# A change to a kernel

A Trainium2 kernel in Tile. Each change is traced through the code before it is run; then its result is given, and at the end why.

## The inputs

From the reference program:

~~~python
D_MODEL = 1024
BATCH = 1
SEQ = 256
DEPTH = 2
DN_HEADS = 8
DN_HEAD_DIM = 128
DN_WIDTH = DN_HEADS * DN_HEAD_DIM
DN_CONV = 4
DN_CHUNK = 64
SWA_Q_HEADS = 16
SWA_KV_HEADS = 2
SWA_HEAD_DIM = 64
SWA_GROUP = SWA_Q_HEADS // SWA_KV_HEADS
SWA_WIDTH = SWA_Q_HEADS * SWA_HEAD_DIM
SWA_KV_WIDTH = SWA_KV_HEADS * SWA_HEAD_DIM
WINDOW = 128
SWA_BLOCK = 128
ROPE_THETA = 500000.0
ROPE_DIM = SWA_HEAD_DIM // 4
D_FF = 2816
FFN_CONV = 3
EPS = 1e-6
IN_SIZES = (3 * DN_WIDTH, DN_WIDTH, DN_HEADS, DN_HEADS, SWA_WIDTH, SWA_KV_WIDTH, SWA_KV_WIDTH, D_MODEL, D_MODEL)
IN_TOTAL = 4 * DN_WIDTH + 2 * DN_HEADS + SWA_WIDTH + 2 * SWA_KV_WIDTH + 2 * D_MODEL
kernel_name = "hybrid_gdn_swa_sink_convffn_adaln"
~~~

The reference program's inputs, by name, type and shape:

~~~text
x: float32 [1, 256, 1024]
c: float32 [1, 1024]
positions: int32 [1, 256]
w_ada: float32 [2, 1024, 6144]
b_ada: float32 [2, 6144]
norm_mix: float32 [2, 1024]
w_in: float32 [2, 1024, 7440]
dn_conv: float32 [2, 4, 3072]
dn_a_log: float32 [2, 8]
dn_dt_bias: float32 [2, 8]
dn_norm: float32 [2, 128]
w_dn_out: float32 [2, 1024, 1024]
swa_q_norm: float32 [2, 64]
swa_k_norm: float32 [2, 64]
swa_sinks: float32 [2, 16]
w_swa_out: float32 [2, 1024, 1024]
w_o: float32 [2, 1024, 1024]
norm_ffn: float32 [2, 1024]
w_up: float32 [2, 1024, 5632]
ffn_conv: float32 [2, 3, 2816]
ffn_conv_b: float32 [2, 2816]
w_down: float32 [2, 2816, 1024]
~~~

## The kernel

This version passes the check below.

~~~python
import numpy as np
import concourse.bass as bass
from concourse import mybir
F32 = mybir.dt.float32
F32R = mybir.dt.float32r
I32 = mybir.dt.int32
AF = mybir.ActivationFunctionType
ALU = mybir.AluOpType
AX = mybir.AxisListType
PSUM = bass.MemoryType.PSUM
P = 128
T = 256
D = 1024
KT = D // P
NL = 2
H = 8
FF = 2816
FT = FF // P
EPS = 1e-6
NEG = -1e30
NQ4 = 7
NCR = 3
CHAIN = "p s i 00 01 10 11 v"
ASOLVE = 4
ZPOS = (2, 4, 6, 8, 10, 11)
ATP = 0
GB0 = 0
AHEAD = 1000
HPC = 4000
ADC = 2
HPN = 20000
NG = 1
NU = 2
HPE = 30000
ALT = 3
HPV = 30000
HPZ = 3000
TL = (8, 0)
FIRST = ((0, 1, 2), (3, 4, 5), (6, 7), ())
PC = {}
_o = 0
for _n, _w in (("b_ada", 48), ("nmix", 8), ("nffn", 8), ("conv", 96), ("fconv", 66), ("fbias", 22),
               ("dnn", 1), ("alog", 8), ("dtb", 8), ("qn", 64), ("kn", 64), ("sink", 16)):
    PC[_n] = (_o, _o + _w)
    _o += _w
NPAR = _o
CC = {}
_o = 0
for _n, _w in (("ident", 128), ("ones_d", 1), ("ones_h", 1), ("triu", 128), ("tril1", 128),
               ("triu1", 128), ("bid", 8), ("blk", 4), ("nblk", 4), ("neven", 1), ("inv", 8), ("one", 1)):
    CC[_n] = (_o, _o + _w)
    _o += _w
NCST = _o
DSPLIT = ((0, 8), (8, 16), (16, 22))
TWO_PI = 6.283185307179586
def _consts():
    c = np.zeros((P, NCST), np.float32)
    def put(n, v):
        c[:, CC[n][0]:CC[n][1]] = v
    i = np.arange(P)
    r, q = i[:, None], i[None, :]
    put("ident", r == q)
    put("ones_d", 1.0 / D)
    put("ones_h", 1.0 / P)
    put("triu", r <= q)
    put("tril1", r > q)
    put("triu1", r < q)
    k8 = ((r // 8) % 4 == np.arange(4)[None, :]).astype(np.float32)
    put("blk", k8)
    put("nblk", -k8)
    put("neven", np.where((r // 16) % 2 == 0, -1.0, 0.0))
    put("bid", (i[:, None] % 8) == np.arange(8)[None, :])
    put("inv", np.power(np.float32(500000.0), -np.arange(8, dtype=np.float32) / np.float32(8))[None, :])
    put("one", 1.0)
    return c
def trunk(tc, xT, cvec, pos, wada, wsa, wbig, wdn, par, cst, out, dbg=None):
    nc = tc.nc
    V, A, G, PE = nc.vector, nc.scalar, nc.gpsimd, nc.tensor
    from contextlib import ExitStack
    es = ExitStack()
    def pool(name, bufs, **kw):
        return es.enter_context(tc.tile_pool(name=name, bufs=bufs, **kw))
    cp = pool("const", 1)
    rawp = pool("wraw", 5)
    whp = pool("wh", 4)
    wlp = pool("wl", 4)
    big = pool("big", 1)
    wk = pool("wk", 2)
    sm = pool("sm", 1)
    accp = pool("acc", 3, space=PSUM)
    dnp = pool("dnps", 3, space=PSUM)
    atp = pool("atps", 2, space=PSUM)
    def DBG(name, ap):
        if dbg is not None and name in dbg:
            if str(ap.dtype) == str(F32R):
                ap = ap.bitcast(F32)
            nc.scalar.dma_start(dbg[name], ap)
    def acc(w=T, name="acc"):
        return accp.tile([P, w], F32, name=name, tag="acc")
    def ps(shape, name="ps"):
        return dnp.tile([P] + list(shape), F32, name=name, tag="dn")
    def pat(shape, name="pat"):
        return atp.tile([P] + list(shape), F32, name=name, tag="at")
    def bd(ap, pos_, n):
        shp = list(ap.shape)
        shp[pos_] = n
        return ap.broadcast_to(shp)
    def bc(ap, pos_, n):
        return bd(ap.unsqueeze(pos_), pos_, n)
    def after(ins, other):
        tc.add_manual_dep(ins.ins, other.ins.name, mybir.DependencyInfo(
            mybir.DependencyClass.NoSync, mybir.DependencyReason.DATA), reason="order")
        return ins
    ct = cp.tile([P, NCST], F32, name="ct")
    pt = cp.tile([P, NL, NPAR], F32, name="pt")
    cact = cp.tile([P, D], F32, name="cact")
    x = cp.tile([P, KT, T], F32, name="x")
    post = cp.tile([P, 2], I32, name="post")
    with tc.high_priority(offset=2 * HPN):
        for i in range(4):
            nc.sync.dma_start(x[:, 2 * i:2 * i + 2], xT[:, 2 * i:2 * i + 2])
        nc.scalar.dma_start(post, pos)
        nc.scalar.dma_start(ct, cst)
        nc.sync.dma_start(cact, cvec)
        nc.sync.dma_start(pt, par)
    def C(n, lo=0, hi=None):
        a, b = CC[n]
        return ct[:, a + lo:(b if hi is None else a + hi)]
    def PR(l, n, lo=0, hi=None):
        a, b = PC[n]
        return pt[:, l, a + lo:(b if hi is None else a + hi)]
    plan = []
    for l in range(NL):
        lead = 4 if l else 0
        plan += [(wbig[l, i], 1024) for i in range(lead)]
        plan += [(wsa[l, i], 864) for i in range(12)]
        plan += [(wbig[l, i], 1024) for i in range(lead, 116)]
        plan += [(wdn[l, f][:, a * P:b * P], (b - a) * P) for f in range(8) for a, b in DSPLIT]
    got = {}
    state = {"n": 0}
    LOOK = 3
    def emit_chunk(i):
        src, n = plan[i]
        raw = rawp.tile([P, n], F32, name="raw", tag="raw")
        nc.sync.dma_start(raw, src)
        h = whp.tile([P, n], F32R, name="wH", tag="wH")
        lo = wlp.tile([P, n], F32R, name="wL", tag="wL")
        A.copy(h, raw)
        V.tensor_tensor(lo, raw, h.bitcast(F32), ALU.subtract)
        got[i] = (h, lo)
    nextc = {"i": 0}
    def weights():
        i = nextc["i"]
        nextc["i"] += 1
        while state["n"] < min(len(plan), i + 1 + LOOK):
            with tc.high_priority(offset=AHEAD):
                emit_chunk(state["n"])
            state["n"] += 1
        return got.pop(i)
    def mm3(o, wh, wl, ah, al, first, last):
        PE.matmul(o, wh, ah, start=first, stop=False)
        PE.matmul(o, wh, al, start=False, stop=False)
        PE.matmul(o, wl, ah, start=False, stop=last)
    def proj(ah, al, w=T, alt=False):
        wh, wl = weights()
        wh = wh.rearrange("p (k n) -> p k n", n=P)
        wl = wl.rearrange("p (k n) -> p k n", n=P)
        p_ = ps([w], name="acc2") if alt else acc(w)
        for kt in range(KT):
            mm3(p_, wh[:, kt], wl[:, kt], ah(kt), al(kt), kt == 0, kt == KT - 1)
        return p_
    mod = [cp.tile([P, 48], F32, name=f"mod{l}") for l in range(NL)]
    modp = [cp.tile([P, 48], F32, name=f"modp{l}") for l in range(NL)]
    A.activation(cact, cact, AF.Silu)
    def early():
        return big.tile([P, D], F32, name="early", tag="q4", bufs=NQ4)
    first = {}
    def ada_load(f):
        with tc.high_priority(offset=AHEAD):
            first[f] = early(), early()
            for g in (1, 0):
                nc.sync.dma_start(first[f][g], wada[0, g * 8 + f])
    def ada_first(f):
        with tc.high_priority(offset=HPN):
            for g in (1, 0):
                after(ada_dot(0, g * 8 + f, first[f][g]), nrm.last)
                ada_cols(0, g, f, f + 1)
    def ada_dot(l, f, raw):
        return V.scalar_tensor_tensor(raw, raw, 1.0, cact, op0=ALU.mult, op1=ALU.mult, accum_out=modp[l][:, f:f + 1])
    def ada_tile(l, f):
        raw = rawp.tile([P, D], F32, name="raw", tag="raw")
        nc.sync.dma_start(raw, wada[l, f])
        ada_dot(l, f, raw)
    a1 = [cp.tile([P, 8], F32, name=f"a1_{l}") for l in range(NL)]
    a2 = [cp.tile([P, 8], F32, name=f"a2_{l}") for l in range(NL)]
    gt1h = [cp.tile([P, 8], F32, name=f"gt1h_{l}") for l in range(NL)]
    def ada_cols(l, g, lo, hi):
        s = slice(g * 8 + lo, g * 8 + hi)
        V.tensor_tensor(mod[l][:, s], modp[l][:, s], PR(l, "b_ada", g * 8 + lo, g * 8 + hi), ALU.add)
        if g == 1:
            V.scalar_tensor_tensor(a1[l][:, lo:hi], mod[l][:, s], 1.0, PR(l, "nmix", lo, hi), op0=ALU.add, op1=ALU.mult)
        if g == 4:
            V.scalar_tensor_tensor(a2[l][:, lo:hi], mod[l][:, s], 1.0, PR(l, "nffn", lo, hi), op0=ALU.add, op1=ALU.mult)
        if g == 2:
            V.tensor_scalar(gt1h[l][:, lo:hi], mod[l][:, s], 0.5, None, op0=ALU.mult)
    adaq = []
    def ada_push(l, groups):
        for g in groups:
            adaq.extend((l, g, f) for f in range(8))
    def ada_step(n=1):
        for _ in range(n):
            if adaq:
                l, g, f = adaq.pop(0)
                ada_tile(l, g * 8 + f)
                if f % 4 == 3:
                    ada_cols(l, g, f - 3, f + 1)
    def seed(r, v):
        V.tensor_scalar(r.bitcast(I32), v.bitcast(I32), -0.5, 1597463007.0, op0=ALU.mult, op1=ALU.add)
    newton = {}
    def rsq_small(v, shape, name):
        r = sm.tile([P] + shape, F32, name=name)
        t = sm.tile([P] + shape, F32, name=name + "_t")
        seed(r, v)
        for _ in range(3):
            V.tensor_tensor(t, r, r, ALU.mult)
            V.scalar_tensor_tensor(t, t, -0.5, v, op0=ALU.mult, op1=ALU.mult)
            last = V.scalar_tensor_tensor(r, t, 1.5, r, op0=ALU.add, op1=ALU.mult)
        newton["last"] = last
        return r
    def t1(name):
        return wk.tile([P, T], F32, name=name, tag="t1", bufs=4)
    def d1(name):
        return wk.tile([P, T], F32, name=name, tag="d1", bufs=4)
    def d2(name, shape=(4, P)):
        return wk.tile([P] + list(shape), F32, name=name, tag="d2", bufs=3)
    def at2(name, shape=(4, P)):
        return wk.tile([P] + list(shape), F32, name=name, tag="at2", bufs=3)
    ssq = {}
    def ssq_add(kt):
        if kt == 0:
            s = wk.tile([P, T], F32, name="ssq", tag="ssq", bufs=1)
            A.activation(s, x[:, 0], AF.Square)
            ssq["t"] = s
        else:
            q = t1("sqx")
            A.activation(q, x[:, kt], AF.Square)
            V.tensor_tensor(ssq["t"], ssq["t"], q, ALU.add)
    class Raw:
        def __init__(self, a, sh):
            self.a, self.sh = a, sh
            self.h = big.tile([P, KT, T + 2], F32R, name="xH", tag="s10")
            self.l = big.tile([P, KT, T + 2], F32R, name="xL", tag="s6")
        def tile(self, kt):
            h, c = self.h[:, kt, 0:T], self.a[:, kt:kt + 1]
            A.activation(h, x[:, kt], AF.Identity, scale=c)
            V.scalar_tensor_tensor(self.l[:, kt, 0:T], x[:, kt], c, h.bitcast(F32), op0=ALU.mult, op1=ALU.subtract)
            h, c = self.h[:, kt, T:T + 2], bd(self.sh[:, kt:kt + 1], 1, 2)
            A.copy(h, c)
            V.tensor_tensor(self.l[:, kt, T:T + 2], c, h.bitcast(F32), ALU.subtract)
        def proj(self, r, scale=1.0, alt=False):
            p_ = proj(lambda kt: self.h[:, kt, 0:T + 2], lambda kt: self.l[:, kt, 0:T + 2], T + 2, alt)
            with tc.high_priority(offset=HPN):
                t = t1("pr")
                V.tensor_tensor(t, p_[:, 0:T], r, ALU.mult)
                c = sm.tile([P, 1], F32, name="pc", bufs=4)
                A.activation(c, p_[:, T:T + 1], AF.Identity, scale=scale)
            return t, c
    class Norm:
        def __init__(self, a, sh):
            self.a, self.sh = a, sh
            pv = ps([2], name="ps_ms")
            for tb in range(2):
                self.first = PE.matmul(pv[:, tb:tb + 1], ssq["t"][:, tb * P:tb * P + P], C("ones_d"),
                                       start=True, stop=True)
            vx = sm.tile([P, 2], F32, name="vx")
            V.tensor_scalar(vx, pv, EPS, None, op0=ALU.add)
            rx = rsq_small(vx, [2], "rx")
            self.last = newton["last"]
            pr = ps([T], name="ps_rx")
            for tb in range(2):
                PE.transpose(pr[:, tb * P:tb * P + P], bd(rx[:, tb:tb + 1], 1, P), C("ident"))
            self.r = wk.tile([P, T], F32, name="rbc", tag="rbc", bufs=1)
            A.copy(self.r, pr)
            self.h = big.tile([P, KT, T], F32R, name="hH", tag="hH")
            self.l = big.tile([P, KT, T], F32R, name="hL", tag="hL")
        def tile(self, kt):
            t = t1("ht")
            V.scalar_tensor_tensor(t, x[:, kt], self.a[:, kt:kt + 1], self.r, op0=ALU.mult, op1=ALU.mult)
            A.activation(self.h[:, kt], t, AF.Identity, bias=self.sh[:, kt:kt + 1])
            V.scalar_tensor_tensor(self.l[:, kt], t, self.sh[:, kt:kt + 1], self.h[:, kt].bitcast(F32),
                                   op0=ALU.add, op1=ALU.subtract)
    cs = cp.tile([P, 2, 2, 8], F32, name="cs")
    def rope_tables():
        pf = t1("pf")[:, 0:2]
        V.tensor_copy(pf, post)
        ang = t1("ang")[:, 0:16].rearrange("p (a b) -> p a b", b=8)
        V.tensor_tensor(ang, bc(pf, 2, 8), bc(C("inv"), 1, 2), ALU.mult)
        parts = []
        rem = TWO_PI
        for _ in range(3):
            m, e = np.frexp(rem)
            p = float(np.ldexp(np.floor(m * 256.0) / 256.0, e))
            parts.append(p)
            rem -= p
        parts.append(float(np.float32(rem)))
        MAGIC = 12582912.0
        for idx, (off, add) in enumerate(((0.25, 0.5 * np.pi), (0.0, 0.0))):
            kf = t1("kf")[:, 0:16].rearrange("p (a b) -> p a b", b=8)
            V.tensor_scalar(kf, ang, float(1.0 / TWO_PI), float(off), op0=ALU.mult, op1=ALU.add)
            V.tensor_scalar(kf, kf, MAGIC, None, op0=ALU.add)
            V.tensor_scalar(kf, kf, -MAGIC, None, op0=ALU.add)
            rr = t1("rr")[:, 0:16].rearrange("p (a b) -> p a b", b=8)
            V.scalar_tensor_tensor(rr, kf, -parts[0], ang, op0=ALU.mult, op1=ALU.add)
            for p in parts[1:]:
                V.scalar_tensor_tensor(rr, kf, -p, rr, op0=ALU.mult, op1=ALU.add)
            if add:
                V.tensor_scalar(rr, rr, float(add), None, op0=ALU.add)
            V.tensor_scalar(rr, rr, 3.1415925, -3.1415925, op0=ALU.min, op1=ALU.max)
            first["sin"] = A.activation(cs[:, idx], rr, AF.Sin)
    def quad(name):
        return big.tile([P, 4, T], F32, name=name, tag="q4", bufs=NQ4)
    with tc.high_priority(offset=HPN):
        for kt in range(KT):
            ssq_add(kt)
        rope_tables()
    for l in range(NL):
        ada_push(l, (2, 4, 3, 5))
        with tc.high_priority(offset=HPN):
            nrm = Norm(a1[l], mod[l][:, 0:8])
        ga = [None, None]
        if l:
            ga[0] = quad("ga0")
            for f in range(4):
                t, c = rawx.proj(nrm.r, 0.5)
                A.activation(ga[0][:, f], t, AF.Tanh, bias=c, scale=0.5)
        hh, hl = nrm.h, nrm.l
        tok = big.tile([P, 2, 1152], F32, name="tok", tag="s10")
        vtok = sm.tile([P, 2, P], F32, name="vtok")
        ab = sm.tile([P, 2, 16], F32, name="ab")
        pa = [[acc(432, name=f"pa{g}_0"), ps([432], name=f"pa{g}_1")] for g in range(3)]
        for quarter in range(4):
            if l == 0:
                for kt in FIRST[quarter]:
                    ada_load(kt)
            for kt in (quarter * 2, quarter * 2 + 1):
                if l == 0:
                    ada_first(kt)
                nrm.tile(kt)
            for g in range(3):
                wh, wl = weights()
                wh = wh.rearrange("p (k n) -> p k n", k=2)
                wl = wl.rearrange("p (k n) -> p k n", k=2)
                for k4 in range(2):
                    kt = quarter * 2 + k4
                    for tb in range(2):
                        sl = slice(tb * P, tb * P + P)
                        o = pa[g][tb]
                        PE.matmul(o, hh[:, kt, sl], wh[:, k4], start=kt == 0, stop=False)
                        PE.matmul(o, hh[:, kt, sl], wl[:, k4], start=False, stop=False)
                        PE.matmul(o, hl[:, kt, sl], wh[:, k4], start=False, stop=kt == KT - 1)
        for tb in range(2):
            A.copy(ab[:, tb], pa[0][tb][:, 0:16])
            A.copy(tok[:, tb, 0:416], pa[0][tb][:, 16:432])
            A.copy(tok[:, tb, 416:848], pa[1][tb])
            A.copy(tok[:, tb, 848:1152], pa[2][tb][:, 0:304])
            A.copy(vtok[:, tb], pa[2][tb][:, 304:432])
        dec = sm.tile([P, 9, 2, 8], F32, name="dec")
        va = dec[:, 0]
        V.tensor_tensor(va, ab[:, :, 0:8], bc(PR(l, "dtb"), 1, 2), ALU.add)
        ev = dec[:, 1]
        V.scalar_tensor_tensor(ev, va, -1.0, va, op0=ALU.mult, op1=ALU.min)
        after(A.activation(ev, ev, AF.Exp), first["sin"])
        dn_ = dec[:, 2]
        V.tensor_scalar(dn_, ev, 2.0, None, op0=ALU.add)
        V.reciprocal(dn_, dn_)
        sv = dec[:, 3]
        V.tensor_tensor(sv, ev, dn_, ALU.mult)
        s2 = dec[:, 4]
        V.tensor_tensor(s2, sv, sv, ALU.mult)
        pl = dec[:, 5]
        V.tensor_scalar(pl, s2, 1.0 / 17, None, op0=ALU.mult)
        for k in (15, 13, 11, 9, 7, 5, 3):
            V.scalar_tensor_tensor(pl, pl, 1.0 / k, s2, op0=ALU.add, op1=ALU.mult)
        V.scalar_tensor_tensor(pl, pl, 1.0, sv, op0=ALU.add, op1=ALU.mult)
        V.tensor_scalar(va, va, 0.0, None, op0=ALU.max)
        V.scalar_tensor_tensor(va, pl, 2.0, va, op0=ALU.mult, op1=ALU.add)
        ea = sm.tile([P, 8], F32, name="ea")
        after(A.activation(ea, PR(l, "alog"), AF.Exp), first["sin"])
        gt = dec[:, 6]
        V.scalar_tensor_tensor(gt, va, -1.0, bc(ea, 1, 2), op0=ALU.mult, op1=ALU.mult)
        beta = dec[:, 7]
        A.activation(beta, ab[:, :, 8:16], AF.Exp, scale=-1.0)
        V.tensor_scalar(beta, beta, 1.0, None, op0=ALU.add)
        V.reciprocal(beta, beta)
        pg = ps([2, 8], name="ps_gc")
        for ch in range(2):
            PE.matmul(pg[:, ch], C("triu"), gt[:, ch], start=True, stop=True)
        gcc = dec[:, 8]
        V.tensor_copy(gcc, pg)
        negc = sm.tile([P, 8], F32, name="negc")
        A.activation(negc, gcc[:, 1], AF.Exp)
        V.tensor_scalar(negc, negc, -1.0, None, op0=ALU.mult)
        ngc = sm.tile([P, 2, 8], F32, name="ngc")
        V.tensor_scalar(ngc, pg, -1.0, None, op0=ALU.mult)
        exps, last_silu = [], []
        dmat = big.tile([P, 16, P], F32, name="dmat", tag="s6")
        egb = big.tile([P, 8, P], F32, name="egb", tag="egb")
        for q4 in range(4):
            hf, ch = q4 // 2, q4 % 2
            pb = ps([4, P], name="ps_gcb")
            for j in range(4):
                PE.transpose(pb[:, j], bd(gcc[:, ch, hf * 4 + j:hf * 4 + j + 1], 1, P), C("ident"))
            if ch == 1:
                A.activation(egb[:, hf * 4:hf * 4 + 4], pb, AF.Exp)
            for j in range(4):
                hd = hf * 4 + j
                A.activation(dmat[:, q4 * 4 + j], pb[:, j], AF.Identity, bias=ngc[:, ch, hd:hd + 1])
            V.scalar_tensor_tensor(dmat[:, q4 * 4:q4 * 4 + 4], bc(C("tril1"), 1, 4), NEG, dmat[:, q4 * 4:q4 * 4 + 4],
                                   op0=ALU.mult, op1=ALU.add)
            exps.append(A.activation(dmat[:, q4 * 4:q4 * 4 + 4], dmat[:, q4 * 4:q4 * 4 + 4], AF.Exp))
        def at(t):
            return lambda kt: t[:, kt]
        kq = [None] * H
        cw = PR(l, "conv").rearrange("p (n t) -> p n t", t=4)
        def conv_tile(hd, which):
            pp_ = proj(at(hh), at(hl))
            if which == 0:
                dst = kq[hd][:, 1]
            elif which == 1:
                dst = kq[hd][:, 0]
            else:
                dst = wk.tile([P, T], F32, name="vv", tag="vv", bufs=2)
            w_ = cw[:, which * 8 + hd]
            with tc.high_priority(offset=HPV):
                cr = wk.tile([P, T], F32, name="cr", tag="cr", bufs=NCR)
                A.copy(cr, pp_)
                A.activation(dst, pp_, AF.Identity, scale=w_[:, 3:4])
                for sft in (1, 2, 3):
                    V.scalar_tensor_tensor(dst[:, sft:], cr[:, :T - sft], w_[:, 3 - sft:4 - sft], dst[:, sft:],
                                           op0=ALU.mult, op1=ALU.add)
                last_silu.append(after(A.activation(dst, dst, AF.Silu), exps[3]))
            return dst
        class Half:
            def __init__(self, hf):
                self.hf = hf
                self.hs = slice(hf * 4, hf * 4 + 4)
                self.v = {}
            def conv(self, j, which):
                v_ = conv_tile(self.hf * 4 + j, which)
                if which == 2:
                    self.v[j] = v_
            def post(self, j):
                hd = self.hf * 4 + j
                v_ = self.v.pop(j)
                if j == 0:
                    self.vt = quad("vt").rearrange("p a (b c) -> p a b c", c=P)
                    self.n2 = sm.tile([P, 2, 4], F32, name="n2", bufs=2)
                pv = pat([2, P], name="ps_vt")
                for ch in range(2):
                    PE.transpose(pv[:, ch], v_[:, ch * P:ch * P + P], C("ident"))
                A.copy(self.vt[:, j], pv)
                k2 = wk.tile([P, T], F32, name="k2", tag="k2", bufs=1)
                A.activation(k2, kq[hd][:, 0], AF.Square)
                pn = pat([2], name="ps_n2")
                for ch in range(2):
                    PE.matmul(pn[:, ch:ch + 1], k2[:, ch * P:ch * P + P], C("one"), start=True, stop=True)
                V.tensor_scalar(self.n2[:, :, j], pn, EPS, None, op0=ALU.add)
            def system(self):
                hf, hs = self.hf, self.hs
                n2 = self.n2
                nk = rsq_small(n2, [2, 4], "nk")
                V.tensor_tensor(nk, nk, n2, ALU.mult)
                sj = sm.tile([P, 2, 4], F32, name="sj")
                V.reciprocal(sj, n2)
                V.tensor_tensor(sj, sj, beta[:, :, hs], ALU.mult)
                kws = sm.tile([P, 4], F32, name="kws")
                V.tensor_tensor(kws, sj[:, 0], dmat[:, hf * 8:hf * 8 + 4, 127], ALU.mult)
                lq = self.lq = big.tile([P, 8, 2, P], F32, name="lq", tag=f"lq{hf}")
                for ch in range(2):
                    for j in range(4):
                        m = ch * 4 + j
                        cs_ = slice(ch * P, ch * P + P)
                        t = kq[hf * 4 + j]
                        pk_ = ps([2, P], name="ps_kk")
                        PE.matmul(pk_, t[:, 0, cs_], t[:, :, cs_], start=True, stop=True)
                        V.scalar_tensor_tensor(lq[:, m], pk_, sj[:, ch, j:j + 1], bc(dmat[:, hf * 8 + m], 1, 2),
                                               op0=ALU.mult, op1=ALU.mult)
                vt = self.vt
                for ch in range(2):
                    for j in range(4):
                        A.activation(vt[:, j, ch], vt[:, j, ch], AF.Identity, scale=nk[:, ch, j:j + 1])
                kw = self.kw = big.tile([P, 4, P], F32, name="kw", tag="kw")
                pv = ps([4, P], name="ps_kt")
                for j in range(4):
                    PE.transpose(pv[:, j], kq[hf * 4 + j][:, 0, 0:P], C("ident"))
                for j in range(4):
                    A.activation(kw[:, j], pv[:, j], AF.Identity, scale=kws[:, j:j + 1])
            def inverse(self):
                lq = self.lq
                um = self.um = quad("um").rearrange("p a (b c) -> p (a b) c", c=P)
                G.memset(um, 0.0)
                quads = [slice(32 * q, 32 * q + 32) for q in range(4)]
                c8 = lambda name: d1(name).rearrange("p (a b) -> p a b", b=32)
                e32 = c8("e32")
                for q in quads:
                    A.copy(e32[q], lq[q, :, 0, q])
                ec = d1("ec")[:, 0:64].rearrange("p (a b) -> p a b", b=8)
                uc = d1("uc")[:, 0:64].rearrange("p (a b) -> p a b", b=8)
                V.tensor_copy(uc, bc(C("bid"), 1, 8))
                V.tensor_scalar(ec, e32[:, :, 0:8], C("nblk", 0, 1), None, op0=ALU.mult)
                for k in range(1, 4):
                    V.scalar_tensor_tensor(ec, e32[:, :, 8 * k:8 * k + 8], C("nblk", k, k + 1), ec,
                                           op0=ALU.mult, op1=ALU.add)
                nbs = []
                for r_ in range(7):
                    nb = sm.tile([P, 8, 8], F32, name="nb", bufs=7)
                    V.stream_shuffle(nb[:, :, r_ + 1:], ec[:, :, r_ + 1:], [(p_ & 24) + r_ for p_ in range(32)])
                    nbs.append(nb)
                for r_ in range(7):
                    nb, c_ = nbs[r_], slice(r_ + 1, 8)
                    for g in range(NG):
                        ms = slice(g * 8 // NG, (g + 1) * 8 // NG)
                        V.tensor_tensor(nb[:, ms, c_], nb[:, ms, c_], bd(uc[:, ms, r_:r_ + 1], 2, 7 - r_), ALU.mult)
                    for g in range(NG):
                        ms = slice(g * 8 // NG, (g + 1) * 8 // NG)
                        V.tensor_tensor(uc[:, ms, c_], uc[:, ms, c_], nb[:, ms, c_], ALU.add)
                u32 = c8("u32")
                for k in range(4):
                    V.tensor_scalar(u32[:, :, 8 * k:8 * k + 8], uc, C("blk", k, k + 1), None, op0=ALU.mult)
                def product(name):
                    ut = c8("ut" + name)
                    V.transpose(ut.rearrange("p a b -> p (a b)"), u32.rearrange("p a b -> p (a b)"))
                    p2 = ps([8, 32], name="ps_y" + name)
                    for j in range(8):
                        for q in quads:
                            PE.matmul(p2[q, j], lq[q, j, 0, q], ut[q, j], start=True, stop=True)
                    yt = c8("yt" + name)
                    A.copy(yt, p2)
                    p3 = ps([8, 32], name="ps_z" + name)
                    for j in range(8):
                        for q in quads:
                            PE.matmul(p3[q, j], yt[q, j], u32[q, j], start=True, stop=True)
                    return p3
                p3 = product("16")
                for k in (0, 2):
                    w_ = slice(8 * k + 8, 8 * k + 16)
                    V.scalar_tensor_tensor(u32[:, :, w_], p3[:, :, w_], C("nblk", k, k + 1), u32[:, :, w_],
                                           op0=ALU.mult, op1=ALU.add)
                p3 = product("32")
                V.scalar_tensor_tensor(u32[:, :, 16:32], p3[:, :, 16:32], C("neven"), u32[:, :, 16:32],
                                       op0=ALU.mult, op1=ALU.add)
                for q in quads:
                    A.copy(um[q, :, q], u32[q])
                ut = c8("ut64")
                V.transpose(ut.rearrange("p a b -> p (a b)"), u32.rearrange("p a b -> p (a b)"))
                for lo, hi in ((quads[0], quads[1]), (quads[2], quads[3])):
                    p2 = ps([8, 32], name="ps_y64")
                    for j in range(8):
                        PE.matmul(p2[hi, j], lq[lo, j, 0, hi], ut[lo, j], start=True, stop=True)
                    yt = c8("yt64")
                    A.copy(yt[hi], p2[hi])
                    p3 = ps([8, 32], name="ps_z64")
                    for j in range(8):
                        PE.matmul(p3[lo, j], yt[hi, j], u32[hi, j], start=True, stop=True)
                    A.mul(um[lo, :, hi], p3[lo], -1.0)
                lo, hi = slice(0, 64), slice(64, 128)
                p1 = ps([8, 64], name="ps_ut128")
                for j in range(8):
                    PE.transpose(p1[lo, j], um[lo, j, lo], C("ident")[lo, lo])
                ut = d2("ut128", (8, 64))
                A.copy(ut[lo], p1[lo])
                p2 = ps([8, 64], name="ps_y128")
                for j in range(8):
                    PE.matmul(p2[hi, j], lq[lo, j, 0, hi], ut[lo, j], start=True, stop=True)
                yt = d2("yt128", (8, 64))
                A.copy(yt[hi], p2[hi])
                p3 = ps([8, 64], name="ps_z128")
                for j in range(8):
                    PE.matmul(p3[lo, j], yt[hi, j], um[hi, j, hi], start=True, stop=True)
                A.mul(um[lo, :, hi], p3[lo], -1.0)
            def solve(self):
                hf, lq, um, vt = self.hf, self.lq, self.um, self.vt
                py = ps([4, P], name="ps_y0")
                for j in range(4):
                    PE.matmul(py[:, j], um[:, j], vt[:, j, 0], start=True, stop=True)
                y0 = d2("y0")
                A.copy(y0, py)
                pS = ps([4, P], name="ps_S")
                for j in range(4):
                    PE.matmul(pS[:, j], self.kw[:, j], y0[:, j], start=True, stop=True)
                s1 = d2("s1")
                A.copy(s1, pS)
                pK = ps([4, P], name="ps_KS")
                for j in range(4):
                    PE.matmul(pK[:, j], kq[hf * 4 + j][:, 0, P:T], s1[:, j], start=True, stop=True)
                for j in range(4):
                    hd = hf * 4 + j
                    V.scalar_tensor_tensor(vt[:, j, 1], pK[:, j], negc[:, hd:hd + 1], vt[:, j, 1],
                                           op0=ALU.mult, op1=ALU.add)
                py = ps([4, P], name="ps_y1")
                for j in range(4):
                    PE.matmul(py[:, j], um[:, 4 + j], vt[:, j, 1], start=True, stop=True)
                y1 = d2("y1")
                A.copy(y1, py)
                pm = ps([2, 4], name="ps_om")
                ozs = []
                for j in range(4):
                    hd = hf * 4 + j
                    qe = d1("qe")[:, 0:P]
                    V.tensor_tensor(qe, kq[hd][:, 1, P:T], egb[:, hd], ALU.mult)
                    po = ps([2, P], name="ps_od")
                    PE.matmul(po[:, 0], y0[:, j], lq[:, j, 1], start=True, stop=True)
                    tc.keep_in_program_order(PE.matmul(po[:, 1], s1[:, j], qe, start=True, stop=False))
                    tc.keep_in_program_order(PE.matmul(po[:, 1], y1[:, j], lq[:, 4 + j, 1], start=False, stop=True))
                    pof = po.rearrange("p a b -> p (a b)")
                    so = d1("so")
                    A.activation(so, pof, AF.Square)
                    sq_ = d1("sq_")
                    A.activation(sq_, kq[hd][:, 1], AF.Square, scale=float(np.sqrt(EPS) * 128.0))
                    V.tensor_tensor(so, so, sq_, ALU.add)
                    for ch in range(2):
                        PE.matmul(pm[:, ch, j:j + 1], so[:, ch * P:ch * P + P], C("ones_h"), start=True, stop=True)
                    oz = zq[hd // 4][:, hd % 4]
                    V.scalar_tensor_tensor(oz, pof, PR(l, "dnn"), oz, op0=ALU.mult, op1=ALU.mult)
                    ozs.append(oz)
                vo_ = sm.tile([P, 2, 4], F32, name="vo_")
                V.tensor_scalar(vo_, pm, EPS * EPS * 128.0, None, op0=ALU.add)
                ro = rsq_small(vo_, [2, 4], "ro")
                for j in range(4):
                    pr_ = ps([T], name="ps_ro")
                    for ch in range(2):
                        PE.transpose(pr_[:, ch * P:ch * P + P], bd(ro[:, ch, j:j + 1], 1, P), C("ident"))
                    oz = ozs[j]
                    V.tensor_tensor(oz, oz, pr_, ALU.mult)
                    o_ = big.tile([P, 2, T], F32R, name="oHL", tag="kq", bufs=H)
                    oo.append(o_)
                    A.copy(o_[:, 0], oz)
                    V.tensor_tensor(o_[:, 1], oz, o_[:, 0].bitcast(F32), ALU.subtract)
        def attention_prep(tb):
            qk = tok[:, tb].rearrange("p (h d) -> p h d", d=64)
            ss = sm.tile([P, 18], F32, name="ss", bufs=2)
            for c3 in range(3):
                sq = at2("sqqk", (8, 64))
                A.activation(sq[:, 0:6], qk[:, c3 * 6:c3 * 6 + 6], AF.Square)
                V.tensor_reduce(ss[:, c3 * 6:c3 * 6 + 6], sq[:, 0:6], axis=AX.X, op=ALU.add)
            V.tensor_scalar(ss, ss, 1.0 / 64, EPS, op0=ALU.mult, op1=ALU.add)
            r = rsq_small(ss, [18], "rqk")
            V.tensor_scalar(rq[:, tb], r[:, 0:16], 0.125, None, op0=ALU.mult)
            kk_ = qk[:, 16:18]
            V.tensor_tensor(kk_, kk_, bc(r[:, 16:18], 2, 64), ALU.mult)
            V.tensor_tensor(kk_, kk_, bc(knq, 1, 2), ALU.mult)
            V.tensor_tensor(qk[:, 0:16, 0:16], qk[:, 0:16, 0:16], bc(PR(l, "qn", 0, 16), 1, 16), ALU.mult)
            cos, sin = bc(cs[:, 0, tb], 1, 18), bc(cs[:, 1, tb], 1, 18)
            x1, x2 = qk[:, :, 0:8], qk[:, :, 8:16]
            t = [t1(f"rt{i}")[:, 0:144].rearrange("p (a b) -> p a b", b=8) for i in range(4)]
            V.tensor_tensor(t[0], x1, cos, ALU.mult)
            V.tensor_tensor(t[1], x2, sin, ALU.mult)
            V.tensor_tensor(t[2], x2, cos, ALU.mult)
            V.tensor_tensor(t[3], x1, sin, ALU.mult)
            V.tensor_tensor(x1, t[0], t[1], ALU.subtract)
            V.tensor_tensor(x2, t[2], t[3], ALU.add)
            kd = t1("kd").rearrange("p (a b c) -> p a b c", a=2, b=2)
            V.tensor_copy(kd, bc(qk[:, 16:18], 2, 2))
            ts = slice(tb * P, tb * P + P)
            for half in range(2):
                pq = pat([4, P], name="ps_qT")
                for j in range(4):
                    pr = half * 4 + j
                    PE.transpose(pq[:, j], tok[:, tb, pr * P:(pr + 1) * P], C("ident"))
                A.copy(qT[:, half * 4:half * 4 + 4, ts], pq)
            pk = pat([2, P], name="ps_kT")
            for g in range(2):
                PE.transpose(pk[:, g], kd[:, g].rearrange("p a b -> p (a b)"), C("ident"))
            A.copy(kT[:, :, ts], pk)
        def attention(tb, kv):
            ts = slice(tb * P, tb * P + P)
            hfs = (slice(0, 64), slice(64, 128))
            pcur = [pat([4, P], name=f"ps_cur{i}") for i in range(2)]
            for j in range(4):
                for i in range(2):
                    PE.matmul(pcur[i][:, j], qT[hfs[i], kv * 4 + j, ts], kT[hfs[i], kv, ts], start=True, stop=True)
            s_ = [at2(f"s{i}") for i in range(2)]
            if tb == 0:
                for i in range(2):
                    V.scalar_tensor_tensor(s_[i], bc(C("triu1"), 1, 4), NEG, pcur[i], op0=ALU.mult, op1=ALU.add)
            else:
                pprv = [pat([4, P], name=f"ps_prv{i}") for i in range(2)]
                for j in range(4):
                    for i in range(2):
                        PE.matmul(pprv[i][:, j], qT[hfs[i], kv * 4 + j, ts], kT[hfs[i], kv, 0:P],
                                  start=True, stop=True)
                for i in range(2):
                    A.copy(s_[i], pcur[i])
                    V.copy_predicated(s_[i], bc(C("triu1"), 1, 4).bitcast(I32), pprv[i])
            po = pat([4, P], name="ps_o")
            vs = slice(kv * 64, kv * 64 + 64)
            for i in range(2):
                s = s_[i]
                hs = slice(kv * 8 + i, kv * 8 + 8, 2)
                mx = sm.tile([P, 4], F32, name="mx", bufs=4)
                V.tensor_reduce(mx, s, axis=AX.X, op=ALU.max)
                nm = sm.tile([P, 4], F32, name="nm", bufs=4)
                V.scalar_tensor_tensor(nm, mx, -1.0, rq[:, tb, hs], op0=ALU.mult, op1=ALU.mult)
                V.tensor_tensor(nm, nm, nsink[:, hs], ALU.min)
                es_ = sm.tile([P, 4], F32, name="es", bufs=4)
                V.tensor_tensor(es_, nm, PR(l, "sink")[:, hs], ALU.add)
                after(A.activation(es_, es_, AF.Exp), last_silu[-1])
                sme = sm.tile([P, 4], F32, name="sme", bufs=4)
                for j in range(4):
                    after(A.activation(s[:, j], s[:, j], AF.Exp, bias=nm[:, j:j + 1],
                                       scale=rq[:, tb, kv * 8 + i + 2 * j:kv * 8 + i + 2 * j + 1],
                                       accum_out=sme[:, j:j + 1]), last_silu[-1])
                V.tensor_tensor(sme, sme, es_, ALU.add)
                V.reciprocal(sme, sme)
                for j in range(4):
                    A.activation(s[:, j], s[:, j], AF.Identity, scale=sme[:, j:j + 1])
                pt_ = pat([4, P], name="ps_pT")
                for j in range(4):
                    PE.transpose(pt_[:, j], s[:, j], C("ident"))
                pc = at2("pc")
                o = po[i * 64:i * 64 + 64]
                if tb == 0:
                    A.copy(pc, pt_)
                    PE.matmul(o, vtok[:, 0, vs], pc, start=True, stop=True)
                else:
                    pp = at2("pp")
                    V.tensor_tensor(pc, pt_, bc(C("triu"), 1, 4), ALU.mult)
                    V.tensor_tensor(pp, pt_, bc(C("tril1"), 1, 4), ALU.mult)
                    PE.matmul(o, vtok[:, 1, vs], pc, start=True, stop=False)
                    tc.keep_in_program_order(PE.matmul(o, vtok[:, 0, vs], pp, start=False, stop=True))
            ks = slice(kv * 4, kv * 4 + 4)
            A.copy(sH[:, ks, ts], po)
            V.tensor_tensor(sL[:, ks, ts], po, sH[:, ks, ts].bitcast(F32), ALU.subtract)
        for hd in range(H):
            kq[hd] = big.tile([P, 2, T], F32, name="kq", tag="kq", bufs=H)
        ha, hb = Half(0), Half(1)
        def chain():
            return tc.high_priority(offset=HPC)
        for j in range(4):
            for which in range(3):
                ha.conv(j, which)
                if j and which == 1:
                    with chain():
                        ha.post(j - 1)
        qT = big.tile([P, 8, T], F32, name="qT", tag="s5")
        kT = big.tile([P, 2, T], F32, name="kT", tag="kT")
        rq = sm.tile([P, 2, 16], F32, name="rq")
        knq = sm.tile([P, 64], F32, name="knq")
        V.tensor_copy(knq[:, 0:16], PR(l, "kn", 0, 16))
        V.tensor_tensor(knq[:, 16:64], PR(l, "kn", 16, 64), PR(l, "qn", 16, 64), ALU.mult)
        nsink = sm.tile([P, 16], F32, name="nsink")
        V.tensor_scalar(nsink, PR(l, "sink"), -1.0, None, op0=ALU.mult)
        prep = list(range(2))
        zq = [None, None]
        def z_tile(f):
            if f % 4 == 0:
                zq[f // 4] = quad("zs")
            z = zq[f // 4][:, f % 4]
            pz = proj(at(hh), at(hl))
            last_silu.append(after(A.activation(z, pz, AF.Silu), exps[3]))
        def attention_prep_all():
            while prep:
                attention_prep(prep.pop(0))
        if ATP == 0:
            attention_prep_all()
        z_tile(0)
        with chain():
            ha.post(3)
            ha.system()
            ha.inverse()
        z_tile(1)
        oo = []
        n = 0
        nz = 2
        for j in range(4):
            if j == ASOLVE:
                with chain():
                    ha.solve()
            if ATP == 1 and j == 1:
                attention_prep_all()
            for which in range(3):
                hb.conv(j, which)
                if j and which == 1:
                    with chain():
                        hb.post(j - 1)
                while nz < 8 and ZPOS[nz - 2] <= n:
                    z_tile(nz)
                    nz += 1
                n += 1
            ada_step(ADC)
        if ASOLVE == 4:
            with chain():
                ha.solve()
        def gate(q, f):
            if f % 4 == 0:
                q[f // 4] = quad("gate")
            A.activation(q[f // 4][:, f % 4], proj(at(hh), at(hl)), AF.Tanh, scale=0.5)
            ada_step()
        lead = 4 if l else 0
        gate(ga, lead)
        sH = big.tile([P, 8, T], F32R, name="sH", tag="s10")
        sL = big.tile([P, 8, T], F32R, name="sL", tag="s6")
        with chain():
            for c in CHAIN.split():
                if c == "p":
                    hb.post(3)
                elif c == "s":
                    hb.system()
                elif c == "i":
                    hb.inverse()
                elif c == "v":
                    hb.solve()
                else:
                    attention(int(c[0]), int(c[1]))
        for f in range(lead + 1, 8):
            gate(ga, f)
        yb = [None, None]
        for f in range(8):
            gate(yb, f)
        for f in range(8):
            y_ = yb[f // 4][:, f % 4]
            V.scalar_tensor_tensor(y_, y_, 1.0, proj(at(sH), at(sL), alt=ALT & 4 and f % 2), op0=ALU.add, op1=ALU.mult)
            ada_step()
        mH = big.tile([P, 8, T], F32R, name="mH", tag="hH")
        mL = big.tile([P, 8, T], F32R, name="mL", tag="hL")
        for f in range(8):
            pp_ = proj(lambda kt: oo[kt][:, 0], lambda kt: oo[kt][:, 1], alt=ALT & 1 and f % 2)
            mt = t1("mt")
            V.scalar_tensor_tensor(mt, ga[f // 4][:, f % 4], 1.0, pp_, op0=ALU.add, op1=ALU.mult)
            V.tensor_tensor(mt, mt, yb[f // 4][:, f % 4], ALU.add)
            A.copy(mH[:, f], mt)
            V.tensor_tensor(mL[:, f], mt, mH[:, f].bitcast(F32), ALU.subtract)
        rawx = Raw(a2[l], mod[l][:, 24:32])
        for f in range(8):
            pp_ = proj(at(mH), at(mL), alt=ALT & 2 and f % 2)
            V.scalar_tensor_tensor(x[:, f], pp_, gt1h[l][:, f:f + 1], x[:, f], op0=ALU.mult, op1=ALU.add)
            with tc.high_priority(offset=HPN):
                ssq_add(f)
                rawx.tile(f)
        if l + 1 < NL:
            adaq.extend((l + 1, g, f) for lo in (0, 4) for g in (1, 0) for f in range(lo, lo + 4))
        with tc.high_priority(offset=HPN):
            nrm = Norm(a2[l], mod[l][:, 24:32])
            hh, hl = nrm.h, nrm.l
        todo = list(range(KT))
        gp = []
        for i in range(FT):
            if i < 8:
                gp.append(big.tile([P, 2, T], F32R, name="g_a", tag="kq", bufs=H))
            else:
                if i % 2 == 0:
                    q = big.tile([P, 2, 2, T], F32R, name="g_b", tag="q4", bufs=NQ4)
                gp.append(q[:, i % 2])
        gH = lambda i: gp[i][:, 0]
        gL = lambda i: gp[i][:, 1]
        fw = PR(l, "fconv").rearrange("p (n t) -> p n t", t=3)
        def tiles(n):
            with tc.high_priority(offset=HPN):
                for _ in range(n):
                    nrm.tile(todo.pop(0))
        for i in range(FT):
            if i < NU:
                pa_, c = rawx.proj(nrm.r)
                tiles(TL[i])
                A.activation(pa_, pa_, AF.Identity, bias=c)
            else:
                pa_ = proj(at(hh), at(hl))
            with tc.high_priority(offset=HPE):
                g = t1("g")
                A.activation(g, pa_, AF.Identity, scale=fw[:, i, 2:3], bias=PR(l, "fbias", i, i + 1))
                for sft in (1, 2):
                    V.scalar_tensor_tensor(g[:, sft:], pa_[:, :T - sft], fw[:, i, 2 - sft:3 - sft], g[:, sft:],
                                           op0=ALU.mult, op1=ALU.add)
                A.activation(g, g, AF.Silu)
            if i < NU:
                t, c = rawx.proj(nrm.r, alt=True)
                V.scalar_tensor_tensor(g, t, c, g, op0=ALU.add, op1=ALU.mult)
            else:
                p_ = proj(at(hh), at(hl), alt=True)
                with tc.high_priority(offset=HPE):
                    V.tensor_tensor(g, g, p_, ALU.mult)
            A.copy(gH(i), g)
            V.tensor_tensor(gL(i), g, gH(i).bitcast(F32), ALU.subtract)
            if i % 2 == 1 and i >= 7:
                ada_step()
        if l + 1 < NL:
            rawx = Raw(a1[l + 1], mod[l + 1][:, 0:8])
        for f in range(8):
            p_ = ps([T], name="acc2") if f % 2 else acc()
            for a, b in DSPLIT:
                wh, wl = weights()
                wh = wh.rearrange("p (k n) -> p k n", n=P)
                wl = wl.rearrange("p (k n) -> p k n", n=P)
                for kt in range(a, b):
                    mm3(p_, wh[:, kt - a], wl[:, kt - a], gH(kt), gL(kt), kt == 0, kt == FT - 1)
            V.scalar_tensor_tensor(x[:, f], p_, mod[l][:, 40 + f:41 + f], x[:, f], op0=ALU.mult, op1=ALU.add)
            if l + 1 < NL:
                ada_step(3)
                with tc.high_priority(offset=HPN):
                    ssq_add(f)
                    rawx.tile(f)
            else:
                nc.sync.dma_start(out[:, f], x[:, f])
    es.close()
def _wbig(w_in, w_dn, w_swa, w_o, w_up, lead):
    tiles = []
    def add(w, cols):
        for a in cols:
            tiles.append(w[:, a:a + P].reshape(KT, P, P).transpose(1, 0, 2).reshape(P, KT * P))
    every = range(0, D, P)
    ga = 4096 + 16 + 1024 + 256
    heads = [[[h * P, 1024 + h * P, 2048 + h * P][i] for i in range(3)] for h in range(H)]
    z = [3072 + i for i in every]
    gates = [ga + i for i in every]
    add(w_in, gates[:lead])
    for h in range(4):
        add(w_in, heads[h])
    add(w_in, z[:2])
    n, nz = 0, 2
    for h in range(4, 8):
        for i in range(3):
            add(w_in, heads[h][i:i + 1])
            while nz < 8 and ZPOS[nz - 2] <= n:
                add(w_in, z[nz:nz + 1])
                nz += 1
            n += 1
    add(w_in, gates[lead:])
    add(w_in, [ga + D + i for i in every])
    add(w_swa, every)
    add(w_dn, every)
    add(w_o, every)
    for i in range(FT):
        add(w_up, [i * P, FF + i * P])
    return np.stack(tiles)
def _layout(i):
    a = {k: np.asarray(v) for k, v in i.items()}
    f = {}
    f["xT"] = a["x"][0].T.reshape(KT, P, T).transpose(1, 0, 2)
    f["cvec"] = np.broadcast_to(a["c"], (P, D))
    f["pos"] = a["positions"][0].reshape(2, P).T
    f["wada"] = a["w_ada"].transpose(0, 2, 1).reshape(NL, 48, P, D)
    sa = a["w_in"][:, :, 4096:4096 + 1296]
    f["wsa"] = sa.reshape(NL, 4, 2, P, 3, 432).transpose(0, 1, 4, 3, 2, 5).reshape(NL, 12, P, 2 * 432)
    f["wbig"] = np.stack([_wbig(a["w_in"][l], a["w_dn_out"][l], a["w_swa_out"][l], a["w_o"][l], a["w_up"][l], 4 if l else 0)
                          for l in range(NL)])
    f["wdn"] = a["w_down"].reshape(NL, FT, P, 8, P).transpose(0, 3, 2, 1, 4).reshape(NL, 8, P, FT * P)
    par = np.zeros((P, NL, NPAR), np.float32)
    def put(n, v):
        par[:, :, PC[n][0]:PC[n][1]] = v
    put("b_ada", a["b_ada"].reshape(NL, 48, P).transpose(2, 0, 1))
    put("nmix", a["norm_mix"].reshape(NL, KT, P).transpose(2, 0, 1))
    put("nffn", a["norm_ffn"].reshape(NL, KT, P).transpose(2, 0, 1))
    put("conv", a["dn_conv"].reshape(NL, 4, 24, P).transpose(3, 0, 2, 1).reshape(P, NL, 96))
    put("fconv", a["ffn_conv"].reshape(NL, 3, FT, P).transpose(3, 0, 2, 1).reshape(P, NL, 66))
    put("fbias", a["ffn_conv_b"].reshape(NL, FT, P).transpose(2, 0, 1))
    put("dnn", a["dn_norm"].T[:, :, None])
    for n, k in (("alog", "dn_a_log"), ("dtb", "dn_dt_bias"), ("qn", "swa_q_norm"), ("kn", "swa_k_norm"), ("sink", "swa_sinks")):
        put(n, a[k][None])
    f["par"] = par
    f["cst"] = _consts()
    return {k: np.ascontiguousarray(v) for k, v in f.items()}
_ORDER = ["xT", "cvec", "pos", "wada", "wsa", "wbig", "wdn", "par", "cst"]
def kernel(**inputs):
    import concourse.bacc as bacc
    import concourse.tile as tile
    from concourse.bass_utils import run_bass_kernel_spmd
    f = _layout(inputs)
    nc = bacc.Bacc("TRN2", target_bir_lowering=False, num_devices=1, dynamic_dma_scratch_size=1024)
    args = [nc.dram_tensor(n, f[n].shape, mybir.dt.from_np(f[n].dtype), kind="ExternalInput").ap() for n in _ORDER]
    out = nc.dram_tensor("out", (P, KT, T), F32, kind="ExternalOutput").ap()
    with tile.TileContext(nc) as tc:
        trunk(tc, *args, out)
    r = run_bass_kernel_spmd(nc, [{n: f[n] for n in _ORDER}], core_ids=[0])
    y = r.results[0]["out"]
    return np.ascontiguousarray(y.transpose(1, 0, 2).reshape(D, T).T)[None]
~~~

## The check

Each version is built for the chip and then run in the instruction-level simulator with its race detector on. The run must end, and the outputs must be finite and agree with the reference within bounds. A version can fail by a data race, a semaphore race, a deadlock, NaN or inf, wrong values, a read of memory that it has not written, or a refusal by the build. The simulator fills memory that was never written with NaN and refuses most reads of bytes that still belong to an earlier tile. Tile gives a tile its slot at its first write; tiles of one tag take their slots in the order in which the code first writes them, while other ready work may be reordered; a deadlock over slots is found when the kernel is built.

## Change 1, to the kernel above

~~~diff
--- before.py
+++ after.py
@@ -27,7 +27,11 @@
 GB0 = 0
 AHEAD = 1000
 HPC = 4000
-ADC = 2
+ADC = (0, 0)
+GST = (1, 1)
+FST = (4,4)
+FSN = ((1,1),(0,1))
+WDN = 1
 HPN = 20000
 NG = 1
 NU = 2
@@ -324,7 +328,8 @@
             ssq_add(kt)
         rope_tables()
     for l in range(NL):
-        ada_push(l, (2, 4, 3, 5))
+        if l == 0:
+            ada_push(l, (2, 4, 3, 5))
         with tc.high_priority(offset=HPN):
             nrm = Norm(a1[l], mod[l][:, 0:8])
         ga = [None, None]
@@ -787,7 +792,7 @@
                     z_tile(nz)
                     nz += 1
                 n += 1
-            ada_step(ADC)
+            ada_step(ADC[l])
         if ASOLVE == 4:
             with chain():
                 ha.solve()
@@ -795,7 +800,7 @@
             if f % 4 == 0:
                 q[f // 4] = quad("gate")
             A.activation(q[f // 4][:, f % 4], proj(at(hh), at(hl)), AF.Tanh, scale=0.5)
-            ada_step()
+            ada_step(GST[l])
         lead = 4 if l else 0
         gate(ga, lead)
         sH = big.tile([P, 8, T], F32R, name="sH", tag="s10")
@@ -839,6 +844,7 @@
                 rawx.tile(f)
         if l + 1 < NL:
             adaq.extend((l + 1, g, f) for lo in (0, 4) for g in (1, 0) for f in range(lo, lo + 4))
+            ada_push(l + 1, (2, 4, 3, 5))
         with tc.high_priority(offset=HPN):
             nrm = Norm(a2[l], mod[l][:, 24:32])
             hh, hl = nrm.h, nrm.l
@@ -881,8 +887,8 @@
                     V.tensor_tensor(g, g, p_, ALU.mult)
             A.copy(gH(i), g)
             V.tensor_tensor(gL(i), g, gH(i).bitcast(F32), ALU.subtract)
-            if i % 2 == 1 and i >= 7:
-                ada_step()
+            if i >= FST[l]:
+                ada_step(FSN[l][i % 2])
         if l + 1 < NL:
             rawx = Raw(a1[l + 1], mod[l + 1][:, 0:8])
         for f in range(8):
@@ -895,7 +901,7 @@
                     mm3(p_, wh[:, kt - a], wl[:, kt - a], gH(kt), gL(kt), kt == 0, kt == FT - 1)
             V.scalar_tensor_tensor(x[:, f], p_, mod[l][:, 40 + f:41 + f], x[:, f], op0=ALU.mult, op1=ALU.add)
             if l + 1 < NL:
-                ada_step(3)
+                ada_step(WDN)
                 with tc.high_priority(offset=HPN):
                     ssq_add(f)
                     rawx.tile(f)
~~~

### Trace

1. The hunks in order.
- Constants: `ADC` becomes `(0, 0)`; `GST`, `FST`, `FSN` and `WDN` are new.
- `ada_push(l, (2, 4, 3, 5))` at the head of the layer now runs only for l = 0.
- `ada_step(ADC[l])` in the second-half conv loop, SBUF tag `raw`.
- `ada_step(GST[l])` in `gate`.
- `ada_push(l + 1, (2, 4, 3, 5))` follows the extension of `adaq` before the second `Norm`.
- In the FFN loop, `if i >= FST[l]: ada_step(FSN[l][i % 2])` replaces the odd-i rule.
- In the down loop, `ada_step(WDN)` replaces `ada_step(3)`.
No PSUM bank, shape or manual semaphore changes. The steps write `modp[l]`, `mod[l]`, `a1[l]`, `a2[l]` and `gt1h[l]`, and rotate `raw` slots.

2. What one step does. `adaq.pop(0)` gives (l, g, f). `ada_tile` loads a `raw` tile and accumulates into `modp[l][:, g*8+f]`. Only when `f % 4 == 3` does `ada_cols(l, g, f - 3, f + 1)` write four columns of `mod`. A column thus exists only after the last item of its group of four has been popped. `ada_step(0)` does nothing, which is legal Python.

3. Layer 0, up to the output projection. The queue holds 32 items: group 2, 4, 3, 5, eight each. The four calls with `ADC[0]` = 0 pop none. `lead` = 0, so `gate(ga, 0)` pops 1, `range(1, 8)` pops 7, the `yb` loop pops 8 and the swa output loop, whose `ada_step()` is unchanged, pops 8. The sum is 24. Is that enough for the `w_o` loop? It reads `gt1h[0]` (group 2), and `rawx.tile` reads `a2[0]` (group 4) and `mod[0][:, 24:32]` (group 3). Pop 24 is (0, 3, 7), which writes `mod[0][:, 28:32]`. The margin is exactly zero, but everything is written before it is read. This closes.

4. The queue at the FFN of layer 0. Eight group-5 items remain. The comprehension `(l + 1, g, f) for lo in (0, 4) for g in (1, 0) for f in range(lo, lo + 4)` adds 16 in this order:
- items 1-4: g = 1, f = 0..3
- items 5-8: g = 0, f = 0..3
- items 9-12: g = 1, f = 4..7
- items 13-16: g = 0, f = 4..7
The push then adds 32. The queue is 56 long.

5. The FFN loop at l = 0. `FST[0]` = 4 and `FSN[0]` = (1, 1), so i = 4..21 pops one each, 18 pops. Trips i = 4..11 finish group 5, so `mod[0][:, 40:48]` is complete before the down loop reads `mod[l][:, 40 + f:41 + f]`. Trips i = 12..21 pop 10 layer-1 items: items 1-8 and (1,1,4), (1,1,5).

6. The down loop at l = 0. Each trip calls `ada_step(WDN)` with `WDN = 1`, then `rawx.tile(f)` on `Raw(a1[l + 1], mod[l + 1][:, 0:8])`. Is every column written in time?
- f = 0: 11 layer-1 items popped; columns 0..3 of g = 1 and g = 0 exist. Good.
- f = 1: 12 popped; (1,1,7) writes `a1[1][:, 4:8]`.
- f = 3: 14 popped; tile(3) reads column 3, written. Good.
- f = 4: 15 popped, the last being (1,0,6). tile(4) reads `a1[1][:, 4:5]`, written, and `bd(self.sh[:, kt:kt + 1], 1, 2)`, which is `mod[1][:, 4:5]`.
- f = 5: 16 popped, and only here does `ada_cols(1, 0, 4, 8)` write `mod[1][:, 4:8]`.
The read at f = 4 therefore precedes the only write to that column in program order.

7. Could something else have written it, or could the scheduler save it? `mod[1]` comes from `cp.tile([P, 48], F32, name=f"mod{l}")` and is written solely in `ada_cols`; `ada_first` serves only layer 0. The tile has its slot because columns 0..3 and 8..15 were written, so the slot itself exists, but column 4 does not hold data. The read is traced first, so the later write becomes a write-after-read dependent of it and waits for it. `A.copy(h, c)` in `Raw.tile` reads never-written bytes on every schedule. In the old version the count was 8 + 3·5 = 23 at f = 4, so the old rate covered it.

8. Is the effect harmless? `self.h[:, 4, T:T + 2]` enters the extra two columns of `rawx.proj` in layer 1. The bias `c` from `p_[:, T:T + 1]` sums over all kt, so it feeds `ga[0]` for f = 0..3 and then the output. The bytes are the simulator's NaN fill, so the read matters.

9. Layer 1, before the output projection. After the down loop 18 layer-1 items are gone (16 plus (1,2,0) and (1,2,1)); 30 remain. The groups 2, 4 and 3 need 22 more. With `lead` = 4 the gates pop 1 + 3 + 8 = 12 and the swa loop pops 8, 20 in all. The last pop is (1,3,5). `mod[1][:, 28:32]` is still unwritten when the `w_o` loop calls `rawx.tile(4)`, which reads `mod[1][:, 28:29]`. The `Norm` tiles read those columns too. This is a second read of the same kind.

10. The FFN of layer 1. `FSN[1]` = (0, 1) with i ≥ 4 pops at i = 5, 7, ..., 21, 9 items. Ten remain at its start, and the down loop has no step for l = 1. Item (1,5,7) is never popped, so `mod[1][:, 44:48]` is never written, yet the down loop reads it at f = 4..7 as the scalar that scales `p_`. This is a third read, directly into `out`.

11. Slots and engines. `ada_tile` and `emit_chunk` share tag `raw` with 5 buffers. Each ada tile is read only by its own `ada_dot`, which needs only `cact`, so a slot always frees without waiting for later code. Moving the steps creates no cycle. The operands of `ada_dot` and `ada_cols` are unchanged SBUF VectorE forms. No space is added.

12. Weighing. The race, deadlock and operand questions close. The first fault met is in the layer-0 down loop at f = 4, where `mod[1][:, 4:5]` is read one pop before its write; it is certain on every schedule, and steps 9 and 10 add two more. The forecast is a read of never-written memory. Because those bytes are NaN-filled, the same fault could be reported as a NaN instead.

Verdict before the run: it reads memory that it has not written, or goes out of bounds (chance of passing: 3 in 100).

### Result

The version read memory that it had not written, or went out of bounds.

~~~text
RuntimeError: Attempt to read data for sbuf tensor mod1_99 (id: 12) accessed memory that's uninitialized
~~~

## Trying a fix

Step 6 found this fault: `mod1_99` is `mod[1]`, read at f = 4 one pop early. Steps 9 and 10 name two later shortages of the same queue. `WDN = 1` is at fault; a rate of 2 supplies all three and keeps the new schedule.

~~~diff
--- before.py
+++ after.py
@@ -32,5 +32,5 @@
 FST = (4,4)
 FSN = ((1,1),(0,1))
-WDN = 1
+WDN = 2
 HPN = 20000
 NG = 1
~~~

Ten layer-1 items precede the down loop, so 16 are popped by f = 2, before column 4 is read at f = 4. After the loop 26 are gone; layer 1 adds 20, giving 46 where 40 suffice before `w_o`. Trips i = 5 and 7 pop the last two, so group 5 is complete. No tile or space is added; the shared `raw` slots are the small remaining risk, below the earlier rate of 3. Chance of passing: 94 in 100.

The patched version passed the check.

The pass in the simulator agrees with the counts of the try; the patched version was not run on a chip. The patch cures the fault: the writes now come before their reads. It gives up the one-step rate in the down loop but keeps the shared queue and the new spread. `FST = (2, 4)` with `WDN = 1` would also close the counts, with exactly 40 layer-1 pops before the `w_o` loop of layer 1; that was not tried.

## Why change 1 failed

The deciding rule comes from the code: a column of `mod` that the queue supplies exists only once the item with `f % 4 == 3` of its group of four is popped.

In the first kernel, the 16 items needed by the down loop had the queue to themselves: eight went in the FFN loop and `ada_step(3)` took the rest by f = 2.

A chip would be harmed: the copy would take stale SBUF bytes into the layer-1 gate bias (not run).

The trace in hindsight. Step 6 decided it, and its pop counts recount correctly.

One side remark in step 7 is false: "the count was 8 + 3·5 = 23 at f = 4". Those are 23 requested pops, but the old queue held 16 items then, so only 16 were popped, all by f = 2. The conclusion that the old rate covered column 4 stands.

The result settles that `mod[1]` is read unwritten. It does not show the reads of steps 9 and 10, since the run stopped first, but their counts hold against the code. By the same counts the patched version has neither fault, and it passed. The doubt about a NaN report is settled: the simulator refused the read.

To carry over. When a change slows or reorders a queue of deferred producers, count the pops at every consumer in each layer, including which pop completes a group that is written only at its last item.
